# A change to a kernel

A Trainium2 kernel in Tile. Each change is traced through the code before it is run; then its result is given, and at the end why.

## The inputs

From the reference program:

~~~python
D_MODEL = 1024
BATCH = 1
SEQ = 512
DEPTH = 2
GRID_W = 64
CTX_LEN = 256
N_MIXERS = 2
N_ATTN_LAYERS = (DEPTH + 1) // 2
N_SSM_LAYERS = DEPTH // 2
EPS = 1e-6
HEAD_DIM = 64
N_HEADS = D_MODEL // HEAD_DIM
N_KV_HEADS = N_HEADS // 4
Q_PER_KV = N_HEADS // N_KV_HEADS
Q_DIM = N_HEADS * HEAD_DIM
QKV_DIM = (N_HEADS + 2 * N_KV_HEADS) * HEAD_DIM
WINDOW = 128
BLOCK = 128
ROPE_FREQS = HEAD_DIM // 4
ROPE_BASE = 10000.0
D_INNER = 2 * D_MODEL
SSM_HEAD_DIM = 64
SSM_HEADS = D_INNER // SSM_HEAD_DIM
SSM_GROUPS = 8
HEADS_PER_GROUP = SSM_HEADS // SSM_GROUPS
D_STATE = 128
D_CONV = 3
CHUNK = 128
CONV_DIM = D_INNER + 2 * SSM_GROUPS * D_STATE
IN_PROJ_DIM = D_INNER + CONV_DIM + 2 * SSM_HEADS
D_FF = ((8 * D_MODEL // 3 + 255) // 256) * 256
kernel_name = "hybrid_swa_ssd_diffusion_trunk"
F32 = jnp.float32
_drawn_inputs = setup_inputs
def setup_inputs(seed: int = 0) -> dict:
    key = jax.random.key(seed)
    ks = jax.random.split(key, 24)
    nrm = lambda k, shape, s: jax.random.normal(k, shape, F32) * s
    dt_init = jnp.exp(jax.random.uniform(ks[16], (N_SSM_LAYERS, 2, SSM_HEADS), F32,
                                         minval=math.log(1e-3), maxval=math.log(1e-1)))
    return {
        "x": nrm(ks[0], (BATCH, SEQ, D_MODEL), 1.0),
        "c": nrm(ks[1], (BATCH, D_MODEL), 1.0),
        "ctx": nrm(ks[2], (BATCH, CTX_LEN, D_MODEL), 1.0),
        "c_ctx": nrm(ks[3], (D_MODEL,), 1.0),
        "ada_w": nrm(ks[4], (DEPTH, D_MODEL, 6 * D_MODEL), 0.5 * D_MODEL ** -0.5),
        "ada_b": nrm(ks[5], (DEPTH, 6 * D_MODEL), 0.01),
        "norm_mix_g": 1.0 + nrm(ks[6], (DEPTH, D_MODEL), 0.05),
        "norm_ffn_g": 1.0 + nrm(ks[7], (DEPTH, D_MODEL), 0.05),
        "attn_w_qkv": nrm(ks[8], (N_ATTN_LAYERS, D_MODEL, QKV_DIM), D_MODEL ** -0.5),
        "attn_w_o": nrm(ks[9], (N_ATTN_LAYERS, Q_DIM, D_MODEL), Q_DIM ** -0.5),
        "attn_sinks": nrm(ks[10], (N_ATTN_LAYERS, N_HEADS), 1.0),
        "ssm_w_in": nrm(ks[11], (N_SSM_LAYERS, D_MODEL, IN_PROJ_DIM), D_MODEL ** -0.5),
        "ssm_conv_w": nrm(ks[12], (N_SSM_LAYERS, D_CONV, CONV_DIM), D_CONV ** -0.5),
        "ssm_conv_b": nrm(ks[13], (N_SSM_LAYERS, CONV_DIM), 0.01),
        "ssm_dt_bias": dt_init + jnp.log(-jnp.expm1(-dt_init)),
        "ssm_A_log": jnp.log(jax.random.uniform(ks[14], (N_SSM_LAYERS, 2, SSM_HEADS), F32, minval=1.0, maxval=16.0)),
        "ssm_D": 1.0 + nrm(ks[15], (N_SSM_LAYERS, SSM_HEADS), 0.1),
        "ssm_norm_g": 1.0 + nrm(ks[17], (N_SSM_LAYERS, D_INNER), 0.05),
        "ssm_w_out": nrm(ks[18], (N_SSM_LAYERS, D_INNER, D_MODEL), D_INNER ** -0.5),
        "ffn_w_gate": nrm(ks[19], (DEPTH, D_MODEL, D_FF), D_MODEL ** -0.5),
        "ffn_w_up": nrm(ks[20], (DEPTH, D_MODEL, D_FF), D_MODEL ** -0.5),
        "ffn_w_down": nrm(ks[21], (DEPTH, D_FF, D_MODEL), D_FF ** -0.5),
        "final_norm_g": 1.0 + nrm(ks[22], (D_MODEL,), 0.05),
    }
def setup_inputs(seed=0):
    import zlib
    import numpy as np
    out = dict(_drawn_inputs(seed))
    spreads = {}
    factors = {'ada_b': 3.406,
     'norm_mix_g': 2.797,
     'attn_sinks': 64.0,
     'ssm_conv_b': 8.0,
     'ssm_D': 44.944,
     'ssm_norm_g': 3.928}
    for name, (base, spread) in spreads.items():
        noise = np.random.default_rng([zlib.crc32(name.encode()), seed]).standard_normal(out[name].shape)
        drawn = base * np.exp(spread * noise) if base else spread * noise
        out[name] = __import__('jax').numpy.asarray(drawn.astype(out[name].dtype))
    for name, factor in factors.items():
        out[name] = (out[name] * factor).astype(out[name].dtype)
    return out
~~~

## The kernel

This version passes the check below. Parts that the changes do not touch are left out, as marked.

~~~python
from contextlib import ExitStack
import numpy as np
import concourse.bass as bass
import concourse.tile as tile
from concourse import mybir
from concourse._compat import with_exitstack
F32 = mybir.dt.float32
F32R = mybir.dt.float32r
AF = mybir.ActivationFunctionType
ALU = mybir.AluOpType
AX = mybir.AxisListType
PSUM = bass.MemoryType.PSUM
P = 128
D = 1024
KT = D // P
L = 512
NL = L // P
C = 256
NC_ = C // P
NT = NL + NC_
# ... lines 21 to 24 left out
DIN = 2048
G = 8
def shape_consts():
    p = np.arange(P)[:, None]
    f = np.arange(P)[None, :]
    ident = (p == f).astype(np.float32)
    tri = [(p <= f), (p >= f), (p > f), (p < f), (p >= 0) & (f >= 0)]
    ssm = np.concatenate([t.astype(np.float32) for t in tri] + [np.where(p <= f, 0.0, NEG), np.where(p >= f, 0.0, NEG)],
                         axis=1).astype(np.float32)
# ... lines 34 to 41 stand in the diff
    ang = np.stack([row, col], axis=-1)[:, :, None].astype(np.float32) * inv
# ... lines 43 to 49 stand in the diff
        self.nc, self.raw, self.pool = nc, raw, pool
        self.n = 0
    def load(self, ap):
        t = self.raw.tile([P, 1024], F32, tag="raw", name=f"raw{self.n}")
        self.n += 1
        s = ap.shape
        self.nc.sync.dma_start(out=t[:, : s[1] * s[2]].rearrange("p (a b) -> p a b", a=s[1]) if s[1] > 1 else t[:, : s[2]],
                               in_=ap if s[1] > 1 else ap[:, 0, :])
        return t
    def split(self, ap, gain=None):
        nc = self.nc
        t = self.load(ap)
        n = ap.shape[1] * ap.shape[2]
        hi = self.pool.tile([P, 1024], F32R, tag="whi", name=f"whi{self.n}")
        lo = self.pool.tile([P, 1024], F32R, tag="wlo", name=f"wlo{self.n}")
        if gain is None:
            nc.scalar.copy(out=hi[:, :n], in_=t[:, :n])
            nc.vector.tensor_tensor(out=lo[:, :n], in0=t[:, :n], in1=hi[:, :n].bitcast(F32), op=ALU.subtract)
        else:
            m = n // ap.shape[1]
            for i in range(ap.shape[1]):
                sl = slice(i * m, (i + 1) * m)
                g = gain[:, i:i + 1]
                nc.scalar.activation(out=hi[:, sl], in_=t[:, sl], func=AF.Copy, scale=g)
                nc.vector.scalar_tensor_tensor(out=lo[:, sl], in0=t[:, sl], scalar=g, in1=hi[:, sl].bitcast(F32),
                                               op0=ALU.mult, op1=ALU.subtract)
        return hi, lo
@with_exitstack
def kernel_body(ctx: ExitStack, tc: tile.TileContext, x, c, ctx_in, c_ctx, ada_w, ada_b,
                      norm_mix_g, norm_ffn_g, w_qkv, w_o, sinks, w_in, conv_w, conv_b, dt_bias,
                      A_log, ssm_D, ssm_norm_g, w_out, ffn_gate, ffn_up, ffn_down, final_g,
                      base_c, att_c, ssm_c, out, dbg=None):
    nc = tc.nc
    dbg = dbg or {}
    xs = [x[0, t * P:(t + 1) * P, :] for t in range(NL)] + [ctx_in[0, t * P:(t + 1) * P, :] for t in range(NC_)]
    cp = ctx.enter_context(tc.tile_pool(name="cp", bufs=1))
    raw = ctx.enter_context(tc.tile_pool(name="raw", bufs=4))
    small = ctx.enter_context(tc.tile_pool(name="small", bufs=4))
    dram = ctx.enter_context(tc.tile_pool(name="dram", bufs=1, space=bass.MemoryType.DRAM))
    def mm3(ps, ah, al, bh, bl, start, stop):
        nc.tensor.matmul(ps, lhsT=ah, rhs=bh, start=start, stop=False)
        nc.tensor.matmul(ps, lhsT=ah, rhs=bl, start=False, stop=False)
        nc.tensor.matmul(ps, lhsT=al, rhs=bh, start=False, stop=stop)
    ident = cp.tile([P, P], F32, name="ident")
# ... lines 94 to 96 left out
    negsink = cp.tile([P, 16], F32, name="negsink")
    sinkb = cp.tile([P, 16], F32, name="sinkb")
    cs = cp.tile([P, KT, 32], F32, name="cs")
    vecA = cp.tile([P, 64], F32, name="vecA")
    vecB = cp.tile([P, P], F32, name="vecB")
# ... lines 102 to 105 left out
    with tc.tile_pool(name="init", bufs=1) as ip, tc.tile_pool(name="initp", bufs=1, space=PSUM) as ipp:
# ... lines 107 to 119 left out
        tp = ipp.tile([P, 512], F32, name="tpA")
        nc.tensor.transpose(tp[:, 0:64], rowsA, ident[0:64, 0:64])
        nc.vector.tensor_copy(out=vecA, in_=tp[:, 0:64])
        nc.scalar.activation(out=cs[:, :, 0:2], in_=tp[:, 48:64].rearrange("p (v k) -> p k v", v=2), func=AF.Silu)
        tq = ipp.tile([P, 512], F32, name="tpB")
        nc.tensor.transpose(tq[:, 0:128], rowsB, ident)
        nc.tensor.transpose(tq[:, 128:256], rowsC, ident)
        nc.vector.tensor_copy(out=vecB, in_=tq[:, 0:128])
        nc.vector.tensor_copy(out=vecC, in_=tq[:, 128:256])
        nc.vector.tensor_scalar(out=negsink, in0=sinkb, scalar1=-1.0, scalar2=None, op0=ALU.mult)
    gmix = [vecA[:, 8 * i:8 * i + 8] for i in range(2)]
    gffn = [vecA[:, 16 + 8 * i:24 + 8 * i] for i in range(2)]
    gssm = vecA[:, 32:48]
    conv_bias = vecB[:, 96:128]
    conv_taps = [vecC[:, 32 * i:32 * i + 32] for i in range(3)]
# ... lines 135 to 172 stand in the diff
        nc.gpsimd.tensor_scalar(out=ss, in0=ss, scalar1=1.0 / n, scalar2=EPS, op0=ALU.mult, op1=ALU.add)
# ... lines 174 to 180 stand in the diff
        for hf in range(2):
            ps = pp.tile([P, 512], F32, tag="tr", name=f"ntr_{name}_{hf}")
            full = tmp.tile([P, 512], F32, tag="nfull", name=f"nfull_{name}_{hf}", bufs=bufs)
            for q in range(4):
                k = 4 * hf + q
# ... lines 186 to 193 stand in the diff
                                    op=ALU.subtract)
    es_w = ExitStack()
    wp = es_w.enter_context(tc.tile_pool(name="wA", bufs=8, reuse_waits="tile"))
    W.pool = wp
    es_o = ExitStack()
    hp = es_o.enter_context(tc.tile_pool(name="hA", bufs=NT, reuse_waits="tile"))
    es_a = ExitStack()
    atp = es_a.enter_context(tc.tile_pool(name="att", bufs=1, reuse_waits="tile"))
# ... lines 202 to 232 stand in the diff
            wh, wl = units[k // 2]
# ... lines 234 to 241 stand in the diff
        t2 = a2.tile([P, 512], F32, tag="rope2", name=f"rp2_{name}", bufs=1)
        nc.vector.tensor_tensor(out=t1[:, :n].rearrange("p (h f) -> p h f", h=nh), in0=ps[:, :n].rearrange("p (h f) -> p h f", h=nh),
                                in1=rope_c[:, t:t + 1, :].broadcast_to([P, nh, 64]), op=ALU.mult)
        v4 = lambda ap: ap.rearrange("p (h a s f) -> p h a s f", h=nh, a=2, s=2)
        sv = rope_s[:, t, :].rearrange("p (a s f) -> p a s f", a=2, s=2)
        for s in range(2):
            nc.vector.tensor_tensor(out=v4(t2[:, :n])[:, :, :, s, :], in0=v4(ps[:, :n])[:, :, :, 1 - s, :],
                                    in1=sv[:, :, s, :].unsqueeze(1).broadcast_to([P, nh, 2, 16]), op=ALU.mult)
        nc.gpsimd.tensor_tensor(out=t1[:, :n], in0=t1[:, :n], in1=t2[:, :n], op=ALU.add)
        return t1[:, :n]
    es_e.close()
    late = es_a.enter_context(tc.tile_pool(name="late", bufs=2, reuse_waits="tile"))
# ... lines 254 to 262 stand in the diff
        nc.scalar.copy(out=v[:, :, 0, :], in_=pv)
        nc.vector.tensor_tensor(out=v[:, :, 1, :], in0=pv, in1=v[:, :, 0, :].bitcast(F32), op=ALU.subtract)
        if t < NL:
            kf = rope(ps, t, 4, f"k{t}")
# ... lines 267 to 273 stand in the diff
        for i, dst in enumerate((kth, ktl)):
            tp = pt.tile([P, 512], F32R, tag="t", name=f"ktp_{t}_{i}")
# ... lines 276 to 287 stand in the diff
        for i in range(2):
            tp = pt.tile([P, 512], F32R, tag="t", name=f"qtp_{t}_{b}_{i}")
            for r in range(4):
                nc.tensor.transpose(tp[:, r * P:(r + 1) * P], q[:, 4 * i + r], identr)
# ... lines 292 to 380 stand in the diff
    gp = ctx.enter_context(tc.tile_pool(name="gate", bufs=1, side="right", reuse_waits="tile"))
    hc = es_h.enter_context(tc.tile_pool(name="hC", bufs=1, side="right", reuse_waits="tile"))
    es_b = ExitStack()
    tb = es_b.enter_context(tc.tile_pool(name="tB", bufs=2, reuse_waits="tile"))
    pB = es_b.enter_context(tc.tile_pool(name="pB", bufs=4, space=PSUM, reuse_waits="tile"))
    x_mid = dram.tile([NT, P, D], F32, name="x_mid")
    def h_tiles(name, ctx_too=True):
        r = [hr.tile([P, KT, L], F32R, tag="lat_hi", name=f"{name}_lh"), hr.tile([P, KT, L], F32R, tag="lat_lo", name=f"{name}_ll")]
        if ctx_too:
            r += [hc.tile([P, KT, C], F32R, tag="ctx_hi", name=f"{name}_ch"), hc.tile([P, KT, C], F32R, tag="ctx_lo", name=f"{name}_cl")]
# ... lines 391 to 403 left out
    def add_gated(xt, ps, gate, hf, tmp, name, bufs=2):
        sl = slice(hf * 512, hf * 512 + 512)
# ... lines 406 to 410 left out
    wo = [[W.split(w_o[0][kk * 256:(kk + 1) * 256, hf * 512:(hf + 1) * 512].rearrange("(k p) n -> p k n", p=P))
           for kk in range(4)] for hf in range(2)]
    tr_b = PP(pB, "tr")
    for t in range(NT):
        v = 0 if t < NL else 1
        xt = tb.tile([P, D], F32, tag="x1", name=f"x1_{t}")
        nc.scalar.dma_start(out=xt, in_=xs[t])
        for hf in range(2):
            ps = pB.tile([P, 512], F32, tag="g", name=f"wo_{t}_{hf}")
            for k in range(KT):
                wh, wl = wo[hf][k // 2]
                sl = slice((k % 2) * 512, (k % 2) * 512 + 512)
                mm3(ps, oh[t][:, k, :], ol[t][:, k, :], wh[:, sl], wl[:, sl], k == 0, k == KT - 1)
# ... lines 424 to 430 stand in the diff
    es_b.close()
    es_o.close()
    if dbg.get("stop") == "xa":
        es_h.close(); es_w.close()
        return
    def ffn(layer, h, xt, gate, es, sections, between):
        nt = len(xt)
        n = nt * P
        ap_ = es.enter_context(tc.tile_pool(name=f"act{layer}", bufs=5, reuse_waits="tile"))
        tf = es.enter_context(tc.tile_pool(name=f"tF{layer}", bufs=2, reuse_waits="tile"))
        pf = es.enter_context(tc.tile_pool(name=f"pF{layer}", bufs=1, space=PSUM, reuse_waits="tile"))
        def up_proj(m):
            cols = slice(m * P, (m + 1) * P)
            sg = tf.tile([P, n], F32, tag="sg", name=f"sg_{layer}_{m}", bufs=1)
            ah = ap_.tile([P, n], F32R, tag="ah", name=f"ah_{layer}_{m}")
            al = ap_.tile([P, n], F32R, tag="al", name=f"al_{layer}_{m}")
            pc = pf.tile([P, 512], F32, tag="c", name=f"pc_{layer}_{m}") if nt > NL else None
            for i, w in enumerate((ffn_gate, ffn_up)):
                wh, wl = W.split(w[layer][:, cols].rearrange("(k p) n -> p k n", p=P))
                wh, wl = wh.rearrange("p (k n) -> p k n", k=KT), wl.rearrange("p (k n) -> p k n", k=KT)
                pl_ = pf.tile([P, 512], F32, tag="gu", name=f"pl_{layer}_{m}_{i}", bufs=2)
                for k in range(KT):
                    mm3(pl_, wh[:, k, :], wl[:, k, :], h[0][:, k, :], h[1][:, k, :], k == 0, k == KT - 1)
                parts = [(pl_, slice(0, L))]
                if nt > NL:
                    pcs = pc[:, i * C:(i + 1) * C]
                    for k in range(KT):
                        mm3(pcs, wh[:, k, :], wl[:, k, :], h[2][:, k, :], h[3][:, k, :], k == 0, k == KT - 1)
                    parts.append((pcs, slice(L, L + C)))
                for ps, sl in parts:
                    if i == 0:
                        nc.scalar.activation(out=sg[:, sl], in_=ps, func=AF.Silu)
                    else:
                        nc.vector.tensor_tensor(out=sg[:, sl], in0=ps, in1=sg[:, sl], op=ALU.mult)
            nc.scalar.copy(out=ah, in_=sg)
            nc.gpsimd.tensor_tensor(out=al, in0=sg, in1=ah.bitcast(F32), op=ALU.subtract)
            return ah, al
        m0 = 0
# ... lines 469 to 475 stand in the diff
                    ps = pf.tile([P, 512], F32, tag="d", name=f"pd_{layer}_{si}_{t}_{hf}", bufs=2)
                    for i in range(size):
# ... lines 478 to 484 stand in the diff
    xt = []
    for t in range(NT):
# ... lines 487 to 505 stand in the diff
        for t in range(NT):
            nc.sync.dma_start(out=dbg["xb"][t], in_=xt[t])
    if dbg.get("stop") == "xb":
        es_f.close(); es_x.close(); es_w.close(); es_h.close()
        return
    hD = h_tiles("hD")
    for t in range(NT):
# ... lines 513 to 519 stand in the diff
    es_s = ExitStack()
    ws = es_s.enter_context(tc.tile_pool(name="wS", bufs=4, reuse_waits="tile"))
    W.pool = ws
    sc = es_s.enter_context(tc.tile_pool(name="sc", bufs=1, reuse_waits="tile"))
    pS = es_s.enter_context(tc.tile_pool(name="pS", bufs=2, space=PSUM, reuse_waits="tile"))
    y_mid = dram.tile([NL, P, DIN], F32, name="y_mid")
    scst = sc.tile([P, 7 * P], F32, name="scst")
    nc.scalar.dma_start(out=scst, in_=ssm_c)
    tri = [scst[:, i * P:(i + 1) * P] for i in range(5)]
    smask = [scst[:, (5 + i) * P:(6 + i) * P] for i in range(2)]
    row2 = sc.tile([P, 64], F32R, name="row2")
    nc.vector.tensor_tensor(out=row2, in0=ident[:, 0:64], in1=ident[:, 64:128], op=ALU.add)
# ... lines 532 to 545 left out
    with tc.tile_pool(name="dtp", bufs=1, reuse_waits="tile") as dp:
        wh, wl = W.split(w_in[0][:, 6144:6208].rearrange("(k p) n -> p k n", p=P))
# ... lines 548 to 553 left out
        tp = pS.tile([P, 512], F32, tag="t", name="dtT", bufs=1)
# ... lines 555 to 566 left out
        nc.vector.reciprocal(out=w, in_=w)
# ... lines 568 to 583 left out
        nc.scalar.copy(out=cum, in_=pcv)
# ... lines 585 to 605 left out
        nc.scalar.copy(out=cums[0:64, :], in_=ct[0:64, :])
        nc.vector.tensor_tensor(out=cums[64:128, :], in0=ct[0:64, :], in1=cums[0:64, :].bitcast(F32), op=ALU.subtract)
    sp = es_s.enter_context(tc.tile_pool(name="sp", bufs=2, reuse_waits="tile"))
    def fm_unit(c0):
        wh, wl = W.split(w_in[0][:, c0:c0 + P].rearrange("(k p) n -> p k n", p=P))
# ... lines 611 to 614 left out
        ps = pS.tile([P, 512], F32, tag="g", name=name)
# ... lines 616 to 627 left out
        r["xt"] = sp.tile([P, NL, 256], F32, tag="xt", name=f"xt_{g}", bufs=1)
# ... lines 629 to 633 left out
        r["C"] = sp.tile([P, L], F32, tag="C", name=f"C_{g}")
# ... lines 635 to 688 left out
        mh, ml = [], []
# ... lines 690 to 750 left out
            a = sp.tile([P, NL, P], F32R, tag="mh", name=f"mh_{g}_{h}", bufs=4)
# ... lines 752 to 763 left out
            nc.tensor.matmul(po, lhsT=r["C"][:, t * P:(t + 1) * P], rhs=H[:, t].rearrange("p d f -> p (d f)"), start=True, stop=True)
# ... lines 765 to 773 left out
            nc.gpsimd.tensor_tensor(out=xd, in0=r["xt"][:, t, :].rearrange("p (h f) -> p h f", h=4), in1=bc64(dskip[:, hd]), op=ALU.mult)
# ... lines 775 to 787 left out
        nxt = project(g + 1) if g + 1 < G else (None, [])
# ... lines 789 to 799 left out
    if dbg.get("stop") == "ym":
        with tc.tile_pool(name="dbgp", bufs=2) as q_:
# ... lines 802 to 807 left out
    xp = es_o.enter_context(tc.tile_pool(name="xres1", bufs=1, reuse_waits="tile"))
    es_w = ExitStack()
    wo_ = es_w.enter_context(tc.tile_pool(name="wO", bufs=8, reuse_waits="tile"))
    W.pool = wo_
    es_y = ExitStack()
    yp = es_y.enter_context(tc.tile_pool(name="yT", bufs=1, reuse_waits="tile"))
    ty = es_y.enter_context(tc.tile_pool(name="tY", bufs=2, reuse_waits="tile"))
    pO = es_y.enter_context(tc.tile_pool(name="pO", bufs=4, space=PSUM, reuse_waits="tile"))
    KO = DIN // P
    yh, yl = [], []
    for t in range(NL):
        a = yp.tile([P, KO, P], F32R, name=f"yh_{t}")
        b = yp.tile([P, KO, P], F32R, name=f"yl_{t}")
        for q in range(4):
# ... lines 822 to 824 left out
            tp = pO.tile([P, 512], F32, tag="tr", name=f"yT_{t}_{q}")
# ... lines 826 to 828 left out
            tv = tp.rearrange("p (k n) -> p k n", k=4)
# ... lines 830 to 834 left out
    xt = []
    for t in range(NL):
        xt.append(xp.tile([P, D], F32, name=f"xs_{t}"))
        nc.scalar.dma_start(out=xt[t], in_=x_mid[t])
    hF = h_tiles("hF", False)
    for hf in range(2):
        units = [W.split(w_out[0][kk * 256:(kk + 1) * 256, hf * 512:(hf + 1) * 512].rearrange("(k p) n -> p k n", p=P),
                         gain=gssm[:, 2 * kk:2 * kk + 2]) for kk in range(8)]
        for t in range(NL):
            ps = pO.tile([P, 512], F32, tag="g", name=f"so_{t}_{hf}")
            for k in range(KO):
                wh, wl = units[k // 2]
                sl = slice((k % 2) * 512, (k % 2) * 512 + 512)
                mm3(ps, yh[t][:, k, :], yl[t][:, k, :], wh[:, sl], wl[:, sl], k == 0, k == KO - 1)
# ... lines 849 to 862 stand in the diff
        nc.vector.scalar_tensor_tensor(out=o, in0=xt[t], scalar=rr, in1=fg, op0=ALU.mult, op1=ALU.mult)
        nc.sync.dma_start(out=out[0, t * P:(t + 1) * P, :], in_=o)
    es_f.close()
    es_w.close()
    es_o.close()
_INS = ['x', 'c', 'ctx', 'c_ctx', 'ada_w', 'ada_b', 'norm_mix_g', 'norm_ffn_g', 'attn_w_qkv', 'attn_w_o', 'attn_sinks',
        'ssm_w_in', 'ssm_conv_w', 'ssm_conv_b', 'ssm_dt_bias', 'ssm_A_log', 'ssm_D', 'ssm_norm_g', 'ssm_w_out',
        'ffn_w_gate', 'ffn_w_up', 'ffn_w_down', 'final_norm_g']
def kernel(**inputs):
# ... lines 872 to 875 left out
    named = [(n, np.ascontiguousarray(inputs[n])) for n in _INS]
    named += list(zip(("const_base", "const_att", "const_ssm"), shape_consts()))
    for name, a in named:
        arrays[f"in_{name}_dram"] = a
        args.append(nc.dram_tensor(f"in_{name}_dram", a.shape, mybir.dt.from_np(a.dtype), kind="ExternalInput").ap())
    args.append(nc.dram_tensor("out_0_dram", (1, L, D), F32, kind="ExternalOutput").ap())
# ... lines 882 to 885 left out
~~~

## The check

Each version is built for the chip and then run in the instruction-level simulator with its race detector on. The run must end, and the outputs must be finite and agree with the reference within bounds. A version can fail by a data race, a semaphore race, a deadlock, NaN or inf, wrong values, a read of memory that it has not written, or a refusal by the build. The simulator fills memory that was never written with NaN and refuses most reads of bytes that still belong to an earlier tile. Tile gives a tile its slot at its first write; tiles of one tag take their slots in the order in which the code first writes them, while other ready work may be reordered; a deadlock over slots is found when the kernel is built. The race detector takes semaphore waits and drains, with what follows from them, as order. Queue order serves between TensorE's matmuls and transposes, except in the row-tile case below; on another engine it does not order a compute instruction's write after an earlier compute instruction's read, whatever the distance. It also counts as data races, when nothing orders them, two engines on one PSUM bank and 32-partition quadrant, reads included; two matmuls from different row tiles of one tiling mode into one bank and quadrant; and two Pool instructions in which different Q7 cores both read or both write the same 16 partitions, the cores being counted from each operand's start partition. A wait on an engine's compute instruction covers its earlier compute instructions. Most reads of SBUF or PSUM bytes last written under another tensor's name are refused, padding included.

## Change 1, to the kernel above

~~~diff
--- before.py
+++ after.py
@@ -34,8 +34,7 @@
     zero = np.zeros((P, P), np.float32)
     prev = np.where(f >= p, 0.0, NEG).astype(np.float32)
     nxt = np.where(f <= p, 0.0, NEG).astype(np.float32)
-    mask_x = np.concatenate([zero, zero, prev, zero, nxt], axis=1)
-    mask_y = np.concatenate([zero, zero, zero, nxt], axis=1)
+    mask = np.concatenate([zero, zero, prev, zero, nxt, zero], axis=1)
     pos = np.arange(L, dtype=np.float32)
     row, col = np.floor(pos / 64).astype(np.float32), (pos % 64).astype(np.float32)
     inv = (np.float32(10000.0) ** (-np.arange(16, dtype=np.float32) / np.float32(16))).astype(np.float32)
@@ -43,7 +42,7 @@
     cos, sin = np.cos(ang).astype(np.float32), np.sin(ang).astype(np.float32)
     rc = np.stack([cos, cos], axis=2).reshape(NL, P, 64).transpose(1, 0, 2).reshape(P, NL * 64)
     rs = np.stack([-sin, sin], axis=2).reshape(NL, P, 64).transpose(1, 0, 2).reshape(P, NL * 64)
-    att = np.concatenate([mask_x, mask_y, rc, rs], axis=1)
+    att = np.concatenate([mask, rc, rs], axis=1)
     return ident, att, ssm
 class Weights:
     def __init__(self, nc, raw, pool):
@@ -135,38 +134,43 @@
     W = Weights(nc, raw, None)
     adat = ctx.enter_context(tc.tile_pool(name="adat", bufs=1))
     gates = {(i, j): dram.tile([2, D], F32, name=f"gate_{i}_{j}") for i in range(2) for j in (2, 5)}
-    def ada(layer, j, pp, gain=None):
-        ps = pp.tile([P, 512], F32, tag="ada", name=f"ada_{layer}_{j}")
-        for k in range(KT):
-            r = W.load(ada_w[layer, k * P:(k + 1) * P, j * D:(j + 1) * D].unsqueeze(1))
-            for ch in range(2):
-                g = 2 * (k % 2) + ch
-                nc.tensor.matmul(ps[32 * g:32 * g + 32, :], lhsT=cs[:, k, :], rhs=r[:, ch * 512:(ch + 1) * 512],
-                                 start=k < 2, stop=k >= KT - 2)
-        sb = adat.tile([P, 512], F32, tag="adasb", name=f"adasb_{layer}_{j}")
+    mod = {(i, j): cp.tile([P, 2, 8], F32, name=f"mod_{i}_{j}") for i in range(2) for j in range(6)}
+    mod_gain = {(i, 1): gmix[i] for i in range(2)} | {(i, 4): gffn[i] for i in range(2)}
+    def ada_chunk(layer, ja, jb, ch, pp):
+        nm = f"{layer}_{ja}_{ch}"
+        ps = pp.tile([P, 512], F32, tag="ada", name=f"ada_{nm}")
+        for u in range(KT // 2):
+            r = raw.tile([P, 1024], F32, tag="raw", name=f"raw_{nm}_{u}")
+            src = ada_w[layer, u * 256:(u + 1) * 256, :].rearrange("(k p) (j n) -> p k j n", p=P, j=6)
+            for i, j in enumerate((ja, jb)):
+                nc.sync.dma_start(out=r.rearrange("p (k j n) -> p k j n", k=2, j=2)[:, :, i, :], in_=src[:, :, j, ch * 256:(ch + 1) * 256])
+            for kk in range(2):
+                k = 2 * u + kk
+                g = k % 4
+                nc.tensor.matmul(ps[32 * g:32 * g + 32, :], lhsT=cs[:, k, :], rhs=r[:, kk * 512:(kk + 1) * 512],
+                                 start=k < 4, stop=k >= 4)
+        sb = adat.tile([P, 512], F32, tag="adasb", name=f"adasb_{nm}")
         nc.vector.tensor_copy(out=sb, in_=ps)
-        tp = pp.tile([P, 512], F32, tag="ada", name=f"adat_{layer}_{j}")
+        tp = pp.tile([P, 512], F32, tag="ada", name=f"adat_{nm}")
         for q in range(4):
             nc.tensor.transpose(tp[:, q * P:(q + 1) * P], sb[:, q * P:(q + 1) * P], ident)
-        tv = tp.rearrange("p (q g s) -> p g q s", q=4, g=4)[:, :, :, 0:2]
-        bias = vecB[:, 48 * layer + 8 * j:48 * layer + 8 * j + 8]
-        mt = cp.tile([P, 2, 8], F32, name=f"mod_{layer}_{j}")
-        m = mt.rearrange("p v k -> p k v")
-        for ch in range(2):
-            mh = m[:, 4 * ch:4 * ch + 4]
-            nc.vector.tensor_tensor(out=mh, in0=tv[:, 2 + ch],
-                                    in1=bias[:, 4 * ch:4 * ch + 4].unsqueeze(2).broadcast_to([P, 4, 2]), op=ALU.add)
-            nc.vector.tensor_tensor(out=mh, in0=tv[:, ch], in1=mh, op=ALU.add)
-        if gain is not None:
-            nc.vector.scalar_tensor_tensor(out=m, in0=m, scalar=1.0, in1=gain.unsqueeze(2).broadcast_to([P, 8, 2]),
-                                           op0=ALU.add, op1=ALU.mult)
-        if j in (2, 5):
-            tg = pp.tile([P, 512], F32, tag="ada", name=f"adag_{layer}_{j}")
-            nc.tensor.transpose(tg[0:16, 0:P], mt.rearrange("p v k -> p (v k)"), ident)
-            rows = adat.tile([16, P], F32, tag="adar", name=f"adar_{layer}_{j}")
-            nc.vector.tensor_copy(out=rows, in_=tg[0:16, 0:P])
-            nc.scalar.dma_start(out=gates[layer, j].rearrange("v (k p) -> (v k) p", p=P), in_=rows)
-        return m
+        part = small.tile([P, 4, 2], F32, tag="adap", name=f"adap_{nm}")
+        nc.vector.tensor_reduce(out=part, in_=tp.rearrange("p (q g s) -> p q s g", q=4, g=4)[:, :, 0:2, :], axis=AX.X, op=ALU.add)
+        for i, j in enumerate((ja, jb)):
+            m = mod[layer, j][:, :, 2 * ch:2 * ch + 2].rearrange("p v k -> p k v")
+            bias = vecB[:, 48 * layer + 8 * j + 2 * ch:48 * layer + 8 * j + 2 * ch + 2]
+            nc.vector.tensor_tensor(out=m, in0=part[:, 2 * i:2 * i + 2], in1=bias.unsqueeze(2).broadcast_to([P, 2, 2]), op=ALU.add)
+            gain = mod_gain.get((layer, j))
+            if gain is not None:
+                nc.vector.scalar_tensor_tensor(out=m, in0=m, scalar=1.0,
+                                               in1=gain[:, 2 * ch:2 * ch + 2].unsqueeze(2).broadcast_to([P, 2, 2]),
+                                               op0=ALU.add, op1=ALU.mult)
+            if j in (2, 5) and ch == 3:
+                tg = pp.tile([P, 512], F32, tag="ada", name=f"adag_{nm}_{j}")
+                nc.tensor.transpose(tg[0:16, 0:P], mod[layer, j].rearrange("p v k -> p (v k)"), ident)
+                rows = adat.tile([16, P], F32, tag="adar", name=f"adar_{nm}_{j}")
+                nc.vector.tensor_copy(out=rows, in_=tg[0:16, 0:P])
+                nc.scalar.dma_start(out=gates[layer, j].rearrange("v (k p) -> (v k) p", p=P), in_=rows)
     def rms(xt, junk, n, name):
         ss = small.tile([P, 1], F32, tag="ss", name=f"ss_{name}")
         nc.scalar.activation(out=junk, in_=xt, func=AF.Square, accum_out=ss)
@@ -174,7 +178,12 @@
         r = small.tile([P, 1], F32, tag="rstd", name=f"rstd_{name}")
         nc.gpsimd.tensor_tensor(out=r, in0=ss, in1=half, op=ALU.pow)
         return r
-    def norm_mod(xt, v, s, b, dh, dl, tmp, pp, name, bufs=2):
+    def affine(out_, in_, s, b, act):
+        if act:
+            nc.scalar.activation(out=out_, in_=in_, func=AF.Identity, scale=s, bias=b)
+        else:
+            nc.vector.tensor_scalar(out=out_, in0=in_, scalar1=s, scalar2=b, op0=ALU.mult, op1=ALU.add)
+    def norm_mod(xt, v, layer, j, dh, dl, tmp, pp, name, bufs=2):
         xn = tmp.tile([P, D], F32, tag="xn", name=f"xn_{name}", bufs=bufs)
         r = rms(xt, xn, D, name)
         nc.vector.tensor_scalar(out=xn, in0=xt, scalar1=r, scalar2=None, op0=ALU.mult)
@@ -186,8 +195,8 @@
                 nc.tensor.transpose(ps[:, q * P:(q + 1) * P], xn[:, k * P:(k + 1) * P], ident)
             for q in range(4):
                 k = 4 * hf + q
-                nc.vector.tensor_scalar(out=full[:, q * P:(q + 1) * P], in0=ps[:, q * P:(q + 1) * P],
-                                        scalar1=s[:, k, v:v + 1], scalar2=b[:, k, v:v + 1], op0=ALU.mult, op1=ALU.add)
+                affine(full[:, q * P:(q + 1) * P], ps[:, q * P:(q + 1) * P], mod[layer, j + 1][:, v, k:k + 1], mod[layer, j][:, v, k:k + 1],
+                       q % 2 == 1)
             fv = full.rearrange("p (k t) -> p k t", k=4)
             nc.scalar.copy(out=dh[:, 4 * hf:4 * hf + 4, :], in_=fv)
             nc.vector.tensor_tensor(out=dl[:, 4 * hf:4 * hf + 4, :], in0=fv, in1=dh[:, 4 * hf:4 * hf + 4, :].bitcast(F32),
@@ -202,31 +211,67 @@
     a2 = es_a.enter_context(tc.tile_pool(name="att2", bufs=2, reuse_waits="tile"))
     es_e = ExitStack()
     early = es_e.enter_context(tc.tile_pool(name="early", bufs=2, reuse_waits="tile"))
-    pg = es_a.enter_context(tc.tile_pool(name="pgA", bufs=2, space=PSUM, reuse_waits="tile"))
-    psS = es_a.enter_context(tc.tile_pool(name="psS", bufs=2, space=PSUM, reuse_waits="tile"))
     pt = es_a.enter_context(tc.tile_pool(name="ptA", bufs=2, space=PSUM, reuse_waits="tile"))
-    acst = atp.tile([P, 640 + 512 + 512], F32, name="acst")
-    mask_x, mask_y = acst[:, 0:640], acst[:, 640:1152]
-    rope_c = acst[:, 1152:1408].rearrange("p (t f) -> p t f", t=NL)
-    rope_s = acst[:, 1408:1664].rearrange("p (t f) -> p t f", t=NL)
+    es_k = ExitStack()
+    pk = es_k.enter_context(tc.tile_pool(name="pkA", bufs=1, space=PSUM, reuse_waits="tile"))
     class PP:
         def __init__(self, pool, tag):
             self.pool, self.tag = pool, tag
         def tile(self, shape, dt, tag=None, name=None):
             return self.pool.tile(shape, dt, tag=self.tag, name=name)
-    gemm_ps, tr_ps = PP(pg, "g"), PP(pt, "t")
-    s1 = ada(0, 1, gemm_ps, gmix[0])
-    b1 = ada(0, 0, gemm_ps)
-    nc.sync.dma_start(out=acst, in_=att_c)
-    hh, hl = [], []
-    order = [4, 5, 0, 1, 2, 3]
-    hh, hl = [None] * NT, [None] * NT
-    for t in order:
+    tr_ps = PP(pt, "t")
+    def col_unit(w, kk, c0):
+        return W.split(w[kk * 256:(kk + 1) * 256, c0:c0 + 512].rearrange("(k p) n -> p k n", p=P))
+    def col_units(w, c0):
+        return [col_unit(w, kk, c0) for kk in range(4)]
+    acst = atp.tile([P, 768 + 512], F32, name="acst")
+    mask = acst[:, 0:768].rearrange("p (a n) -> p a n", a=2)
+    rope_c = acst[:, 768:1024].rearrange("p (t f) -> p t f", t=NL)
+    rope_s = acst[:, 1024:1280].rearrange("p (t f) -> p t f", t=NL)
+    pairs = [(4, 5), (0, 1), (2, 3)]
+    xn, hh, hl, kvp = {}, {}, {}, {}
+    def load_x(t):
         xt = early.tile([P, D], F32, tag="xt", name=f"xt0_{t}")
-        nc.scalar.dma_start(out=xt, in_=xs[t])
+        nc.sync.dma_start(out=xt, in_=xs[t])
+        xn[t] = early.tile([P, D], F32, name=f"xn0_{t}", bufs=1)
+        r = rms(xt, xn[t], D, f"l0_{t}")
+        nc.vector.tensor_scalar(out=xn[t], in0=xt, scalar1=r, scalar2=None, op0=ALU.mult)
         hh[t] = hp.tile([P, KT, P], F32R, tag="hi", name=f"h0hi_{t}")
         hl[t] = hp.tile([P, KT, P], F32R, tag="lo", name=f"h0lo_{t}")
-        norm_mod(xt, 0 if t < NL else 1, s1, b1, hh[t], hl[t], early, tr_ps, f"l0_{t}")
+        kvp[t] = pk.tile([P, 512], F32, name=f"kvp_{t}")
+    kv = []
+    for ch in range(4):
+        ada_chunk(0, 0, 1, ch, tr_ps)
+        if ch == 0:
+            for p_ in pairs:
+                for t in p_:
+                    load_x(t)
+        kv.append(col_unit(w_qkv[0], ch, 1024))
+        if ch == 3:
+            nc.sync.dma_start(out=acst, in_=att_c)
+        for ta, tb_ in pairs:
+            v = 0 if ta < NL else 1
+            ps = pt.tile([P, 512], F32, tag="t", name=f"ntr0_{ch}_{ta}")
+            pv = ps.rearrange("p (a k n) -> p k a n", a=2, k=2)
+            full = early.tile([P, 2, 2, P], F32, tag="nfull", name=f"nfull0_{ch}_{ta}")
+            for i, t in enumerate((ta, tb_)):
+                for kk in range(2):
+                    k = 2 * ch + kk
+                    nc.tensor.transpose(pv[:, kk, i, :], xn[t][:, k * P:(k + 1) * P], ident)
+            for kk in range(2):
+                k = 2 * ch + kk
+                affine(full[:, :, kk, :], pv[:, kk], mod[0, 1][:, v, k:k + 1], mod[0, 0][:, v, k:k + 1], kk == 1)
+            for i, t in enumerate((ta, tb_)):
+                sl = slice(2 * ch, 2 * ch + 2)
+                nc.scalar.copy(out=hh[t][:, sl, :], in_=full[:, i])
+                nc.vector.tensor_tensor(out=hl[t][:, sl, :], in0=full[:, i], in1=hh[t][:, sl, :].bitcast(F32), op=ALU.subtract)
+        for p_ in pairs:
+            for t in p_:
+                for kk in range(2):
+                    k = 2 * ch + kk
+                    wh, wl = kv[ch]
+                    sl = slice(kk * 512, kk * 512 + 512)
+                    mm3(kvp[t], hh[t][:, k, :], hl[t][:, k, :], wh[:, sl], wl[:, sl], k == 0, k == KT - 1)
     def gemm_tok(t, units, name):
         ps = pg.tile([P, 512], F32, tag="g", name=name)
         for k in range(KT):
@@ -234,8 +279,6 @@
             sl = slice((k % 2) * 512, (k % 2) * 512 + 512)
             mm3(ps, hh[t][:, k, :], hl[t][:, k, :], wh[:, sl], wl[:, sl], k == 0, k == KT - 1)
         return ps
-    def col_units(w, c0):
-        return [W.split(w[kk * 256:(kk + 1) * 256, c0:c0 + 512].rearrange("(k p) n -> p k n", p=P)) for kk in range(4)]
     def rope(ps, t, nh, name):
         n = nh * 64
         t1 = a2.tile([P, 512], F32, tag="rope1", name=f"rp1_{name}", bufs=1)
@@ -254,9 +297,8 @@
     kth = atp.tile([P, 4, L + C], F32R, name="kth")
     ktl = atp.tile([P, 4, L + C], F32R, name="ktl")
     vhl = [None] * NT
-    kv = col_units(w_qkv[0], 1024)
-    for t in order:
-        ps = gemm_tok(t, kv, f"kv_{t}")
+    for t in (4, 5, 0, 1, 2, 3):
+        ps = kvp[t]
         v = atp.tile([P, 4, 2, 64], F32R, name=f"vhl_{t}")
         vhl[t] = v
         pv = ps[:, 256:512].rearrange("p (g d) -> p g d", g=4)
@@ -267,7 +309,7 @@
         else:
             kf = ps[:, 0:256]
         kf = kf.rearrange("p (g d) -> p g d", g=4).unsqueeze(2).broadcast_to([P, 4, 2, 64])
-        kk = a2.tile([P, 2, 4, 2, 64], F32R, tag="qhl", name=f"kk_{t}")
+        kk = a2.tile([P, 2, 4, 2, 64], F32R, tag="qhl", name=f"kk_{t}", bufs=1)
         nc.scalar.copy(out=kk[:, 0], in_=kf)
         nc.vector.tensor_tensor(out=kk[:, 1], in0=kf, in1=kk[:, 0].bitcast(F32), op=ALU.subtract)
         k0 = (t - NL) * P if t >= NL else C + t * P
@@ -276,12 +318,15 @@
             for g in range(4):
                 nc.tensor.transpose(tp[:, g * P:(g + 1) * P], kk[:, i, g], identr)
             nc.scalar.copy(out=dst[:, :, k0:k0 + P], in_=tp.rearrange("p (g k) -> p g k", g=4).bitcast(F32))
+    es_k.close()
+    pg = es_a.enter_context(tc.tile_pool(name="pgA", bufs=2, space=PSUM, reuse_waits="tile"))
+    psS = es_a.enter_context(tc.tile_pool(name="psS", bufs=2, space=PSUM, reuse_waits="tile"))
     qT = {}
     def q_tile(t, b, units):
         ps = gemm_tok(t, units, f"q_{t}_{b}")
         qf = rope(ps, t, 8, f"q{t}_{b}") if t < NL else ps[:, :]
         qf = qf.rearrange("p (h d) -> p h d", h=8)
-        q = a2.tile([P, 8, 2, 64], F32R, tag="qhl", name=f"qhl_{t}_{b}")
+        q = a2.tile([P, 8, 2, 64], F32R, tag="qhl", name=f"qhl_{t}_{b}", bufs=1)
         nc.scalar.copy(out=q[:, :, 0, :], in_=qf)
         nc.vector.tensor_tensor(out=q[:, :, 1, :], in0=qf, in1=q[:, :, 0, :].bitcast(F32), op=ALU.subtract)
         o = late.tile([P, 8, P], F32R, tag="qT", name=f"qT_{t}_{b}")
@@ -292,89 +337,96 @@
             nc.scalar.copy(out=o[:, 4 * i:4 * i + 4, :], in_=tp.rearrange("p (g k) -> p g k", g=4).bitcast(F32))
         qT[t, b] = o
     oh, ol = [None] * NT, [None] * NT
-    def attend(t, b):
-        q = qT.pop((t, b))
-        if b == 0:
+    pend = {}
+    def scores(t, b, gg):
+        q = qT[t, b]
+        g = 2 * b + gg
+        nm = f"{t}_{g}"
+        k_lo, k_hi = max(0, t - 1), min(NL - 1, t + 1)
+        keys = [NL, NL + 1] + (list(range(k_lo, k_hi + 1)) if t < NL else [])
+        n = len(keys) * P
+        pr = [late.tile([P, 2, 640], F32, tag="pr", name=f"pr_{nm}_{i}", bufs=4) for i in range(2)]
+        mx = small.tile([P, 4], F32, tag="mx", name=f"mx_{nm}")
+        den = small.tile([P, 4], F32, tag="den", name=f"den_{nm}")
+        for r in range(4):
+            S = psS.tile([P, 1024], F32, tag="S", name=f"S_{nm}_{r}")
+            pv = pr[r // 2][:, r % 2, :n]
+            for i, kk in enumerate((kth, ktl)):
+                nc.tensor.matmul(S[:, 256:512], lhsT=q[:, 4 * gg + r, :], rhs=kk[:, g, 0:C], start=i == 0, stop=i == 1)
+                if t < NL:
+                    nc.tensor.matmul(S[:, 512:512 + n - C], lhsT=q[:, 4 * gg + r, :],
+                                     rhs=kk[:, g, C + k_lo * P:C + (k_hi + 1) * P], start=i == 0, stop=i == 1)
+            sv = S[:, 256:256 + n]
+            if t < NL:
+                mk = acst[:, 0:n]
+                if t == 0:
+                    mk = mask[:, :, 0:256]
+                    sv, pv = sv.rearrange("p (a n) -> p a n", a=2), pv.rearrange("p (a n) -> p a n", a=2)
+                nc.vector.tensor_tensor_reduce(out=pv, in0=sv, in1=mk, scale=1.0, scalar=-3e38,
+                                               op0=ALU.add, op1=ALU.max, accum_out=mx[:, r:r + 1])
+            else:
+                nc.vector.tensor_reduce(out=mx[:, r:r + 1], in_=sv, axis=AX.X, op=ALU.max)
+                nc.scalar.copy(out=pv, in_=sv)
+        nm4 = small.tile([P, 4], F32, tag="nm4", name=f"nm4_{nm}")
+        ns = negsink[:, 4 * g:4 * g + 4]
+        nc.vector.scalar_tensor_tensor(out=nm4, in0=mx, scalar=-0.125, in1=ns, op0=ALU.mult, op1=ALU.min)
+        es = small.tile([P, 4], F32, tag="es", name=f"es_{nm}")
+        nc.gpsimd.tensor_tensor(out=es, in0=nm4, in1=sinkb[:, 4 * g:4 * g + 4], op=ALU.add)
+        nc.scalar.activation(out=es, in_=es, func=AF.Exp)
+        for r in range(4):
+            pv = pr[r // 2][:, r % 2, :n]
+            nc.scalar.activation(out=pv, in_=pv, func=AF.Exp, bias=nm4[:, r:r + 1], scale=0.125, accum_out=den[:, r:r + 1])
+        rin = small.tile([P, 4], F32, tag="rin", name=f"rin_{nm}")
+        nc.vector.tensor_tensor(out=den, in0=den, in1=es, op=ALU.add)
+        nc.vector.reciprocal(out=rin, in_=den)
+        for r in range(4):
+            pv = pr[r // 2][:, r % 2, :n]
+            nc.vector.tensor_scalar(out=pv, in0=pv, scalar1=rin[:, r:r + 1], scalar2=None, op0=ALU.mult)
+        pend[t, b, gg] = (keys, pr)
+    def values(t, b, gg):
+        keys, pr = pend.pop((t, b, gg))
+        g = 2 * b + gg
+        nm = f"{t}_{g}"
+        if g == 0:
             oh[t] = hp.tile([P, KT, P], F32R, tag="hi", name=f"ohi_{t}")
             ol[t] = hp.tile([P, KT, P], F32R, tag="lo", name=f"olo_{t}")
-        if t < NL:
-            k_lo, k_hi = max(0, t - 1), min(NL - 1, t + 1)
-            keys = [(NL, 0), (NL + 1, P)] + [(i, C + i * P) for i in range(k_lo, k_hi + 1)]
-        else:
-            keys = [(NL, 0), (NL + 1, P)]
-        n = len(keys) * P
-        for gg in range(2):
-            g = 2 * b + gg
-            nm = f"{t}_{g}"
-            pr = [late.tile([P, 2, 640], F32, tag="pr", name=f"pr_{nm}_{i}", bufs=3) for i in range(2)]
-            mx = small.tile([P, 4], F32, tag="mx", name=f"mx_{nm}")
-            den = small.tile([P, 4], F32, tag="den", name=f"den_{nm}")
-            srcs = []
+        po = pg.tile([P, 512], F32, tag="g", name=f"po_{nm}")
+        for ki, kt in enumerate(keys):
+            tp = pt.tile([P, 512], F32, tag="t", name=f"ptp_{nm}_{ki}")
             for r in range(4):
-                S = psS.tile([P, 1024], F32, tag="S", name=f"S_{nm}_{r}")
-                for i, kk in enumerate((kth, ktl)):
-                    nc.tensor.matmul(S[:, 256:512], lhsT=q[:, 4 * gg + r, :], rhs=kk[:, g, 0:C], start=i == 0, stop=i == 1)
-                    if t < NL:
-                        nc.tensor.matmul(S[:, 512:512 + n - C], lhsT=q[:, 4 * gg + r, :],
-                                         rhs=kk[:, g, C + k_lo * P:C + (k_hi + 1) * P], start=i == 0, stop=i == 1)
-                sv = S[:, 256:256 + n]
-                if t < NL:
-                    mask = mask_y if t == 0 else mask_x[:, :n]
-                    nc.vector.tensor_tensor_reduce(out=pr[r // 2][:, r % 2, :n], in0=sv, in1=mask, scale=1.0, scalar=-3e38,
-                                                   op0=ALU.add, op1=ALU.max, accum_out=mx[:, r:r + 1])
-                else:
-                    nc.vector.tensor_reduce(out=mx[:, r:r + 1], in_=sv, axis=AX.X, op=ALU.max)
-                    nc.scalar.copy(out=pr[r // 2][:, r % 2, :n], in_=sv)
-            nm4 = small.tile([P, 4], F32, tag="nm4", name=f"nm4_{nm}")
-            ns = negsink[:, 4 * g:4 * g + 4]
-            nc.vector.scalar_tensor_tensor(out=nm4, in0=mx, scalar=-0.125, in1=ns, op0=ALU.mult, op1=ALU.min)
-            es = small.tile([P, 4], F32, tag="es", name=f"es_{nm}")
-            nc.gpsimd.tensor_tensor(out=es, in0=nm4, in1=sinkb[:, 4 * g:4 * g + 4], op=ALU.add)
-            nc.scalar.activation(out=es, in_=es, func=AF.Exp)
-            for r in range(4):
-                nc.scalar.activation(out=pr[r // 2][:, r % 2, :n], in_=pr[r // 2][:, r % 2, :n], func=AF.Exp, bias=nm4[:, r:r + 1], scale=0.125,
-                                     accum_out=den[:, r:r + 1])
-            rin = small.tile([P, 4], F32, tag="rin", name=f"rin_{nm}")
-            nc.vector.tensor_tensor(out=den, in0=den, in1=es, op=ALU.add)
-            nc.vector.reciprocal(out=rin, in_=den)
-            for r in range(4):
-                nc.vector.tensor_scalar(out=pr[r // 2][:, r % 2, :n], in0=pr[r // 2][:, r % 2, :n], scalar1=rin[:, r:r + 1], scalar2=None, op0=ALU.mult)
-            po = pg.tile([P, 512], F32, tag="g", name=f"po_{nm}")
-            for ki, (kt, _) in enumerate(keys):
-                tp = pt.tile([P, 512], F32, tag="t", name=f"ptp_{nm}_{ki}")
-                for r in range(4):
-                    nc.tensor.transpose(tp[:, r * P:(r + 1) * P], pr[r // 2][:, r % 2, ki * P:(ki + 1) * P], ident)
-                ph = late.tile([P, 512], F32R, tag="ph", name=f"ph_{nm}_{ki}")
-                pl = late.tile([P, 512], F32R, tag="pl", name=f"pl_{nm}_{ki}")
-                nc.scalar.copy(out=ph, in_=tp)
-                nc.vector.tensor_tensor(out=pl, in0=tp, in1=ph.bitcast(F32), op=ALU.subtract)
-                vv = vhl[kt][:, g].rearrange("p s d -> p (s d)")
-                nc.tensor.matmul(po, lhsT=vv, rhs=ph, start=ki == 0, stop=False)
-                nc.tensor.matmul(po, lhsT=vv, rhs=pl, start=False, stop=ki == len(keys) - 1)
-            pov = po.rearrange("p (a e q) -> p a e q", a=2, e=2)
-            of = late.tile([P, 2, P], F32, tag="of", name=f"of_{nm}", bufs=1)
-            nc.scalar.copy(out=of[0:64], in_=pov[64:128, :, 0, :])
-            nc.scalar.copy(out=of[64:128], in_=pov[0:64, :, 1, :])
-            nc.vector.tensor_tensor(out=of[0:64], in0=pov[0:64, :, 0, :], in1=of[0:64], op=ALU.add)
-            nc.vector.tensor_tensor(out=of[64:128], in0=pov[64:128, :, 1, :], in1=of[64:128], op=ALU.add)
-            nc.scalar.copy(out=oh[t][:, 2 * g:2 * g + 2, :], in_=of)
-            nc.gpsimd.tensor_tensor(out=ol[t][:, 2 * g:2 * g + 2, :], in0=of, in1=oh[t][:, 2 * g:2 * g + 2, :].bitcast(F32),
-                                    op=ALU.subtract)
-    qw0 = col_units(w_qkv[0], 0)
-    torder = [0, 1, 2, 3, 4, 5]
-    q_tile(0, 0, qw0)
-    for i, t in enumerate(torder):
-        if i + 1 < NT:
-            q_tile(torder[i + 1], 0, qw0)
-        if i == 0:
-            qw1 = col_units(w_qkv[0], 512)
-            ada(0, 2, gemm_ps)
-            s2 = ada(0, 4, gemm_ps, gffn[0])
-            b2 = ada(0, 3, gemm_ps)
-            ada(0, 5, gemm_ps)
-        q_tile(t, 1, qw1)
-        attend(t, 0)
-        attend(t, 1)
+                nc.tensor.transpose(tp[:, r * P:(r + 1) * P], pr[r // 2][:, r % 2, ki * P:(ki + 1) * P], ident)
+            ph = late.tile([P, 512], F32R, tag="ph", name=f"ph_{nm}_{ki}")
+            pl = late.tile([P, 512], F32R, tag="pl", name=f"pl_{nm}_{ki}")
+            nc.scalar.copy(out=ph, in_=tp)
+            nc.vector.tensor_tensor(out=pl, in0=tp, in1=ph.bitcast(F32), op=ALU.subtract)
+            vv = vhl[kt][:, g].rearrange("p s d -> p (s d)")
+            nc.tensor.matmul(po, lhsT=vv, rhs=ph, start=ki == 0, stop=False)
+            nc.tensor.matmul(po, lhsT=vv, rhs=pl, start=False, stop=ki == len(keys) - 1)
+        pov = po.rearrange("p (a e q) -> p a e q", a=2, e=2)
+        of = late.tile([P, 2, P], F32, tag="of", name=f"of_{nm}", bufs=1)
+        nc.scalar.copy(out=of[0:64], in_=pov[64:128, :, 0, :])
+        nc.scalar.copy(out=of[64:128], in_=pov[0:64, :, 1, :])
+        nc.vector.tensor_tensor(out=of[0:64], in0=pov[0:64, :, 0, :], in1=of[0:64], op=ALU.add)
+        nc.vector.tensor_tensor(out=of[64:128], in0=pov[64:128, :, 1, :], in1=of[64:128], op=ALU.add)
+        nc.scalar.copy(out=oh[t][:, 2 * g:2 * g + 2, :], in_=of)
+        nc.gpsimd.tensor_tensor(out=ol[t][:, 2 * g:2 * g + 2, :], in0=of, in1=oh[t][:, 2 * g:2 * g + 2, :].bitcast(F32),
+                                op=ALU.subtract)
+    qw = [col_units(w_qkv[0], 0), col_units(w_qkv[0], 512)]
+    work = [(t, b) for t in (4, 5, 0, 1, 2, 3) for b in range(2)]
+    seq = [(t, b, gg) for t, b in work for gg in range(2)]
+    chunks = [(0, 3, 4, ch) for ch in range(4)] + [(0, 2, 5, ch) for ch in range(4)]
+    q_tile(*work[0], qw[0])
+    q_tile(*work[1], qw[1])
+    scores(*seq[0])
+    for i in range(len(seq)):
+        if i + 1 < len(seq):
+            scores(*seq[i + 1])
+        values(*seq[i])
+        if i % 2 == 1 and i // 2 + 2 < len(work):
+            t, b = work[i // 2 + 2]
+            q_tile(t, b, qw[b])
+        if i % 2 == 1 and i >= 5 and chunks:
+            ada_chunk(*chunks.pop(0), tr_ps)
     es_a.close()
     es_h = ExitStack()
     hr = ctx.enter_context(tc.tile_pool(name="hR", bufs=1, side="right", reuse_waits="tile"))
@@ -424,7 +476,7 @@
             add_gated(xt, ps, G1[v], hf, tb, f"o_{t}_{hf}")
         nc.scalar.dma_start(out=x_mid[t], in_=xt)
         dh, dl = h_slice(h2, t)
-        norm_mod(xt, v, s2, b2, dh, dl, tb, tr_b, f"l0f_{t}", bufs=1)
+        norm_mod(xt, v, 0, 3, dh, dl, tb, tr_b, f"l0f_{t}", bufs=1)
     if "xa" in dbg:
         for t in range(NT):
             nc.sync.dma_start(out=dbg["xa"][t], in_=x_mid[t])
@@ -469,7 +521,10 @@
         for si, size in enumerate(sections):
             ms = range(m0, m0 + size)
             m0 += size
-            acts = [up_proj(m) for m in ms]
+            acts = []
+            for m in ms:
+                acts.append(up_proj(m))
+                between(m, pf)
             wd = [W.split(ffn_down[layer][m * P:(m + 1) * P, :].unsqueeze(1)) for m in ms]
             for t in range(nt):
                 for hf in range(2):
@@ -478,7 +533,6 @@
                         mm3(ps, acts[i][0][:, t * P:(t + 1) * P], acts[i][1][:, t * P:(t + 1) * P],
                             wd[i][0][:, hf * 512:(hf + 1) * 512], wd[i][1][:, hf * 512:(hf + 1) * 512], i == 0, i == size - 1)
                     add_gated(xt[t], ps, gate[0 if t < NL else 1], hf, tf, f"d_{layer}_{si}_{t}_{hf}")
-            between(si, pf)
         return tf, pf
     es_x = ExitStack()
     xp = es_x.enter_context(tc.tile_pool(name="xres", bufs=1, reuse_waits="tile"))
@@ -487,19 +541,10 @@
         xt.append(xp.tile([P, D], F32, name=f"xr_{t}"))
         nc.scalar.dma_start(out=xt[t], in_=x_mid[t])
     G2 = load_gate(0, 5, 2)
-    mods = {}
-    def ada_between(si, pp):
-        if si == 0:
-            mods["s1"] = ada(1, 1, pp, gmix[1])
-        elif si == 1:
-            mods["b1"] = ada(1, 0, pp)
-        elif si == 2:
-            ada(1, 2, pp)
-        elif si == 3:
-            mods["s2"] = ada(1, 4, pp, gffn[1])
-        elif si == 4:
-            mods["b2"] = ada(1, 3, pp)
-            ada(1, 5, pp)
+    chunks = [(1, 0, 1, ch) for ch in range(4)] + [(1, 2, 5, ch) for ch in range(4)] + [(1, 3, 4, ch) for ch in range(4)]
+    def ada_between(m, pp):
+        if m % 2 == 0 and chunks:
+            ada_chunk(*chunks.pop(0), pp)
     es_f = ExitStack()
     tf, pf = ffn(0, h2, xt, G2, es_f, [4, 4, 4, 4, 4, 2], ada_between)
     if "xb" in dbg:
@@ -513,7 +558,7 @@
         if t < NL:
             nc.scalar.dma_start(out=x_mid[t], in_=xt[t])
         dh, dl = h_slice(hD, t)
-        norm_mod(xt[t], 0 if t < NL else 1, mods["s1"], mods["b1"], dh, dl, tf, PP(pf, "tr"), f"l1_{t}", bufs=1)
+        norm_mod(xt[t], 0 if t < NL else 1, 1, 0, dh, dl, tf, PP(pf, "tr"), f"l1_{t}", bufs=1)
     es_f.close()
     es_x.close()
     es_w.close()
@@ -849,14 +894,14 @@
             add_gated(xt[t], ps, G1[0], hf, ty, f"so_{t}_{hf}", bufs=1)
             if hf == 1:
                 dh, dl = h_slice(hF, t)
-                norm_mod(xt[t], 0, mods["s2"], mods["b2"], dh, dl, ty, PP(pO, "tr"), f"l1f_{t}", bufs=1)
+                norm_mod(xt[t], 0, 1, 3, dh, dl, ty, PP(pO, "tr"), f"l1f_{t}", bufs=1)
     es_y.close()
     G2 = load_gate(1, 5, 1)
     es_f = ExitStack()
     xp = es_f.enter_context(tc.tile_pool(name="fgp", bufs=1, reuse_waits="tile"))
     fg = xp.tile([P, D], F32, name="fg")
     nc.scalar.dma_start(out=fg, in_=final_g.partition_broadcast(P))
-    tf, pf = ffn(1, hF, xt, G2, es_f, [4, 4, 4, 4, 4, 2], lambda si, pp: None)
+    tf, pf = ffn(1, hF, xt, G2, es_f, [4, 4, 4, 4, 4, 2], lambda m, pp: None)
     for t in range(NL):
         o = tf.tile([P, D], F32, tag="xn", name=f"out_{t}", bufs=2)
         rr = rms(xt[t], o, D, f"fin_{t}")
~~~

### Trace

1. Hunks in order.
 - `shape_consts`: one `mask` of six 128-column blocks; `att` is 768+256+256 = 1280 columns.
 - `ada` becomes `ada_chunk`: 256 columns of two `j` per call, `raw` tiles with two DMAs each, PSUM tag `ada`, small tag `adap`, and twelve `mod` tiles created up front.
 - `affine` and `norm_mod` read `mod[layer, j+1]` and `mod[layer, j]`, with half the columns on ScalarE.
 - Front of attention: six `kvp` banks in `pkA`, six `xn0_` tiles, pairwise normalisation, k/v matmuls per chunk.
 - `qhl` goes to bufs=1; `pkA` closes before `pgA` and `psS` open.
 - `attend` splits into `scores` and `values`; `pr` gets bufs=4; tile order is 4,5,0,1,2,3; `chunks` are popped in the loop.
 - `ffn` calls `between(m, pf)` after each `up_proj`; `ada_between` pops from a list of twelve layer-1 chunks.
 - Later `norm_mod` calls take layer and `j`.

2. `ada_chunk` layout. `r` viewed "(k j n)" is 2·2·256 = 1024. The destination `[:, :, i, :]` is [128, 2, 256], matching `src[:, :, j, ch*256:...]`. `r[:, kk*512:(kk+1)*512]` holds 256 columns of `ja` and then 256 of `jb` for one k. With `g = k % 4`, k=0..3 start quadrants 0..3 and k=4..7 add to them. Each quadrant has its own zero region according to the Trainium skill's PSUM page, so a start in one does not clear another. After the transposes, q=0,1 belong to `ja` and q=2,3 to `jb`. The reduction over g gives `part` [128, 4, 2], and `part[:, 2*i:2*i+2]` is (k, v), the shape of `m`. The bias offset 48·layer+8·j+2·ch matches the old vector. The values are right.

3. PSUM banks. The front holds `ptA` 2 + `pkA` 6 = 8. Later it is `ptA` 2 + `pgA` 2 + `psS` 2 tiles of 4 KiB (4 banks) = 8. The space fits. Each `kvp[t]` starts only at k=0 (ch=0) in its own bank, so no other group's start clears its bits.

4. SBUF in the attention phase, relative to the passing version: `acst` loses 384·4 = 1536 bytes, `qhl` loses 4096, `pr` gains 5120, and `adap` gains 4·32 = 128. The net is −384 bytes. The `early` pool is xt 8192 + xn 6·4096 + nfull 2·2048 = 36864. The `late` pool that replaces it is qT 8192 + pr 20480 + ph and pl 8192 + of 1024 = 37888, so the peak stays with `late`. There were already twelve `mod` tiles before. No growth at the peak.

5. Pair normalisation. `pv[:, kk, i, :]` receives the transpose of tile i for k=2·ch+kk. `full[:, :, kk, :]` and `pv[:, kk]` are both [128, 2, 128], and `full[:, i]` is [128, 2, 128] for `hh[t][:, 2ch:2ch+2, :]`. Both tiles of each pair share v. The added `AF.Identity` computes func(scale·in+bias) with [128,1] pointers and a PSUM input, which ScalarE may read. For layer 0, `ada_chunk(0, 0, 1, ch)` writes exactly k=2ch and 2ch+1 before `affine` reads them.

6. Masks. For t=1 and 2, n=640 gives zero, zero, prev, zero, nxt. For t=3, n=512 gives zero, zero, prev, zero. For t=0, `mask[:, :, 0:256]` with row length 384 takes columns 0–255 (zeros) and 384–639 (zero, nxt), aligned with keys 4, 5, 0, 1. The rope offsets 768 and 1024 match `att`. Correct.

7. Do slots deadlock in the new loop? `qT` has two slots: `scores(seq[1])` is the last reader of work 0, and `q_tile(work[2])` comes at the end of i=1. Work 1 is last read by `scores(seq[3])` at i=2, and work 3 is written at the end of i=3. `pr` has four slots: at trip i only seq i and i+1 are live. For `hi`, `oh[4]` is first written at i=0, after both q tiles of 4 have read `hh[4]`. `oh[5]` comes at i=4 after `q_tile(5,1)` at i=3, and `oh[0]` at i=8 after i=7. `qw[1]` takes the weight slots of `kv`, whose readers precede it. No cycle.

8. Are all layer-0 chunks produced? `seq` has 12·2 = 24 entries. The pop condition `i % 2 == 1 and i >= 5` holds at i=5,7,...,23, ten times, against a list of 8. All of `mod[0,2..5]` is written, and both gates are stored at ch=3, before the output phase.

9. Are all layer-1 chunks produced? The list is `[(1, 0, 1, ch) ...] + [(1, 2, 5, ch) ...] + [(1, 3, 4, ch) ...]`, 4+4+4 = 12. The pop is `if m % 2 == 0 and chunks`. D_FF = ((2730+255)//256)·256 = 11·256 = 2816, which is 22 blocks of 128, matching sections 4+4+4+4+4+2 = 22. So m runs 0..21.
 - m=0 pops (1,0,1,0), and m=2,4,6 pop the rest of that group.
 - m=8,10,12,14 pop (1,2,5,0..3).
 - m=16,18,20 pop (1,3,4,0), (1,3,4,1), (1,3,4,2).
 - m=21 is odd and pops nothing.
 That is 11 pops, and (1,3,4,3) remains.

10. Could something else pop it? `chunks` is a name introduced by this diff, and every printed use of the layer-1 list is in `ada_between`. The second `ffn` passes `lambda m, pp: None`. An unchanged left-out line cannot call the new `ada_chunk`. So the leftover is never run.

11. What does that chunk own? With ch=3 it writes `mod[1,3][:, :, 6:8]` and `mod[1,4][:, :, 6:8]`. No other line writes those columns: chunks 0–2 cover 0:2, 2:4 and 4:6. Both tiles already have slots through the earlier chunks, so the omission is of bytes inside a live tile. No gate is missing, because the `j in (2, 5)` chunks all ran.

12. Are they read? `norm_mod(xt[t], 0, 1, 3, ...)` in the SSM output phase runs for t=0 at hf=1. Inside it, with hf=1, q=2 gives k=6 and reads `mod[1, 4][:, 0, 6:7]` and `mod[1, 3][:, 0, 6:7]` as scale and bias on VectorE. q=3 gives k=7 on ScalarE. The `cp` pool is open for the whole kernel with one slot per name, so those bytes hold nothing from an earlier tile. They were never written, and the simulator filled them with NaN. The layer-1 `norm_mod(..., 1, 0, ...)` before it is covered by the first four chunks.

13. Remaining places. In `pf`, tags gu 2, c 1, d 2, ada 1 and tr 1 make 7 banks. The single `ada` slot is freed by the copy before `tp` and by the reduction before `tg`. No stop there.

14. Weighing. Layouts, masks, banks and slots hold. One fault is certain on every schedule: eleven even m against twelve chunks leaves the last quarter of the layer-1 FFN shift and scale unwritten, and the norm before the second FFN reads it. The first event is a read of never-written SBUF; NaN in `full` and the output would follow from it, which makes E the neighbouring label. The forecast is a failure by the unwritten read.

Verdict before the run: it reads memory that it has not written, or goes out of bounds (chance of passing: 3 in 100).

### Result

The version read memory that it had not written, or went out of bounds.

~~~text
RuntimeError: Attempt to read data for sbuf tensor mod_1_4_127 (id: 28) accessed memory that's uninitialized
~~~

## Trying a fix

Steps 9 to 12 found it: `mod_1_4` in the message is the FFN scale tile whose columns 6:8 chunk (1, 3, 4, 3) never wrote. The repair must supply a twelfth pop before `ffn(0, ...)` ends; `m == 21`, the last call, gives it without moving the others.

~~~diff
--- before.py
+++ after.py
@@ -544,5 +544,5 @@
     chunks = [(1, 0, 1, ch) for ch in range(4)] + [(1, 2, 5, ch) for ch in range(4)] + [(1, 3, 4, ch) for ch in range(4)]
     def ada_between(m, pp):
-        if m % 2 == 0 and chunks:
+        if (m % 2 == 0 or m == 21) and chunks:
             ada_chunk(*chunks.pop(0), pp)
     es_f = ExitStack()
~~~

The even m from 0 to 20 pop eleven chunks and m=21 pops the twelfth, so columns 6:8 of `mod[1, 3]` and `mod[1, 4]` are written before the second FFN norm. No tile tag or bank is added; the last chunk reuses `raw`, `adasb`, `adap` and `ada` as its predecessors did. The attention loop already drains its eight chunks in ten chances. What remains is a race or wrong value that the aborted run had not reached. Chance of passing: 90 in 100.

The patched version passed the check.

The run confirms that the twelfth pop completes layer 1; the patched version was not run on a chip. The patch cures the fault and gives up nothing of the change. "must supply a twelfth pop before `ffn(0, ...)` ends" is too narrow: `ffn` returns `pf` and `es_f` stays open, so a pop between that return and `es_f.close()` would also write the columns before the second FFN's norm. That placement was not run.

## Why change 1 failed

The rule that decides the case, that a read of never-written SBUF as scale or bias is refused, comes from the check and the message. Before the change, each `ada` call of layer 1 wrote a whole `mod` tile, and `ada_between` named one or two calls for each of the first five of six sections, so no count of pops had to match a list's length. The code settles the chip: the scale and shift of the last 256 model columns would be whatever SBUF held, so the second FFN would get wrong input (not run).

The trace in hindsight. The forecast was right, and steps 9, 11 and 12 decided it. Step 12's "never written" holds: only a chunk with ch = 3 reaches columns 6:8. The patched version, which differs only in the pop condition, settles the doubts of steps 3, 4, 7 and 13 over banks, space and slots for the check. Step 10 rested partly on left-out lines being unchanged.

To carry over. When work is cut into a list of chunks that a loop callback pops under a condition, count the calls that satisfy the condition against the list's length, and trace any leftover chunk to the columns that only it writes.
